# A change to a kernel

A Trainium2 kernel in raw Bass for eight cores. Each change is traced through the code before it is run; then its result is given, and at the end why.

## The inputs

From the reference program:

~~~python
D_MODEL = 2048
BATCH = 8
SEQ = 2048
DEPTH = 1
HEAD_DIM = 64
BLOCK = 128
SWA_WINDOW = 128
SWA_Q_HEADS = (D_MODEL // 2) // HEAD_DIM
SWA_KV_HEADS = max(1, SWA_Q_HEADS // 8)
SWA_GROUP = SWA_Q_HEADS // SWA_KV_HEADS
DIFF_V_DIM = 2 * HEAD_DIM
DIFF_HEADS = (D_MODEL // 2) // DIFF_V_DIM
D_FF = -(-(8 * D_MODEL) // (3 * 256)) * 256
PLE_DIM = 256
EPS = 1e-6
W_SWA_Q = SWA_Q_HEADS * HEAD_DIM
W_SWA_KV = SWA_KV_HEADS * HEAD_DIM
W_DIFF_QK = DIFF_HEADS * 2 * HEAD_DIM
W_DIFF_V = DIFF_HEADS * DIFF_V_DIM
IN_WIDTH = W_SWA_Q + 2 * W_SWA_KV + 2 * W_DIFF_QK + W_DIFF_V
SPLITS = tuple(int(c) for c in np.cumsum([W_SWA_Q, W_SWA_KV, W_SWA_KV, W_DIFF_QK, W_DIFF_QK]))
MIX_WIDTH = W_SWA_Q + W_DIFF_V
kernel_name = "hybrid_swa_sink_diff_attn_block"
def setup_inputs(seed: int = 0) -> dict:
    key = jax.random.key(seed)
    ks = jax.random.split(key, 24)
    f32 = jnp.float32
    def w(k, shape, fan_in):
        return jax.random.normal(k, shape, f32) * (fan_in ** -0.5)
    def gain(k, shape):
        return 1.0 + 0.01 * jax.random.normal(k, shape, f32)
    return {
        "x": jax.random.normal(ks[0], (BATCH, SEQ, D_MODEL), f32),
        "p": jax.random.normal(ks[1], (DEPTH, BATCH, SEQ, PLE_DIM), f32),
        "g_attn": gain(ks[2], (DEPTH, D_MODEL)),
        "w_in": w(ks[3], (DEPTH, D_MODEL, IN_WIDTH), D_MODEL),
        "qn_swa": gain(ks[4], (DEPTH, HEAD_DIM)),
        "kn_swa": gain(ks[5], (DEPTH, HEAD_DIM)),
        "sinks": jax.random.normal(ks[6], (DEPTH, SWA_Q_HEADS), f32),
        "qn_diff": gain(ks[7], (DEPTH, HEAD_DIM)),
        "kn_diff": gain(ks[8], (DEPTH, HEAD_DIM)),
        "lambda_q1": 0.1 * jax.random.normal(ks[9], (DEPTH, HEAD_DIM), f32),
        "lambda_k1": 0.1 * jax.random.normal(ks[10], (DEPTH, HEAD_DIM), f32),
        "lambda_q2": 0.1 * jax.random.normal(ks[11], (DEPTH, HEAD_DIM), f32),
        "lambda_k2": 0.1 * jax.random.normal(ks[12], (DEPTH, HEAD_DIM), f32),
        "g_sub": gain(ks[13], (DEPTH, DIFF_V_DIM)),
        "w_out": w(ks[14], (DEPTH, MIX_WIDTH, D_MODEL), MIX_WIDTH),
        "g_ffn": gain(ks[15], (DEPTH, D_MODEL)),
        "w_gate": w(ks[16], (DEPTH, D_MODEL, D_FF), D_MODEL),
        "w_up": w(ks[17], (DEPTH, D_MODEL, D_FF), D_MODEL),
        "w_down": w(ks[18], (DEPTH, D_FF, D_MODEL), D_FF),
        "g_ple": gain(ks[19], (DEPTH, D_MODEL)),
        "w_ple_gate": w(ks[20], (DEPTH, D_MODEL, D_MODEL), D_MODEL),
        "w_ple_proj": w(ks[21], (DEPTH, PLE_DIM, D_MODEL), PLE_DIM),
        "g_ple_out": gain(ks[22], (DEPTH, D_MODEL)),
    }
~~~

## The kernel

This version passes the check below. Parts that the changes do not touch are left out, as marked.

~~~python
import numpy as np
from contextlib import ExitStack
import concourse.bass as bass
import concourse.mybir as mybir
from concourse.bass_utils import run_bass_kernel_spmd
F32 = mybir.dt.float32
BF16 = mybir.dt.bfloat16
ALU = mybir.AluOpType
AF = mybir.ActivationFunctionType
S = 2048
D = 2048
DFF = 5632
NF = DFF // 128
EPS = 1e-6
NEG = -30000.0
COMPUTE = ('pe', 'act', 'dve', 'pool', 'sp')
class Prog:
    def __init__(self, nc):
        self.nc = nc
        self.engs = {e: [] for e in COMPUTE}
        self.lanes = {e: [] for e in COMPUTE}
        self.res_w = {}
        self.res_r = {}
        self.bar = set()
    def barrier(self):
        self.bar = {(ln, len(lst) - 1) for ln, lst in self.lanes.items() if lst}
    def op(self, eng, fn, reads=(), writes=(), lane=None):
        ln = lane or eng
        if ln not in self.lanes:
            self.lanes[ln] = []
        best = {}
        def need(dl, di):
            if dl not in COMPUTE:
                if dl == ln:
                    return
                di = len(self.lanes[dl]) - 1
            if best.get(dl, -1) < di:
                best[dl] = di
        for r in reads:
            w = self.res_w.get(r)
            if w is not None:
                need(*w)
        for w in writes:
            lw = self.res_w.get(w)
            if lw is not None:
                need(*lw)
            for dl, di in self.res_r.get(w, {}).items():
                need(dl, di)
        for dl, di in self.bar:
            need(dl, di)
        deps = set(best.items())
        idx = len(self.lanes[ln])
        ent = dict(eng=eng, fn=fn, deps=deps, lane=ln, idx=idx, flag=(lane is not None),
                   dma=(lane is not None))
        self.lanes[ln].append(ent)
        self.engs[eng].append(ent)
        for r in reads:
            self.res_r.setdefault(r, {})[ln] = idx
        for w in writes:
            self.res_w[w] = (ln, idx)
            self.res_r[w] = {}
        return (ln, idx)
    def emit(self):
# ... lines 64 to 66 left out
        for eng in COMPUTE:
            for e in self.engs[eng]:
                for (ln, i) in e['deps']:
                    self.lanes[ln][i]['flag'] = True
        for ln, lst in self.lanes.items():
            if lst:
                lst[-1]['flag'] = True
        for ln, lst in self.lanes.items():
            c = 0
            for e in lst:
                if e['flag']:
                    c += 16 if e['dma'] else 1
                e['cnt'] = c
        with ExitStack() as st:
            sems = {}
            for ln, lst in self.lanes.items():
                if lst:
                    sems[ln] = st.enter_context(nc.semaphore("s_" + ln))
            block = st.enter_context(nc.Block())
            totals = {ln: lst[-1]['cnt'] for ln, lst in self.lanes.items() if lst}
            def run(engname, engobj):
                waited = {}
                for e in self.engs[engname]:
                    for (ln, i) in sorted(e['deps']):
                        v = self.lanes[ln][i]['cnt']
                        if waited.get(ln, 0) < v:
                            engobj.wait_ge(sems[ln], v)
                            waited[ln] = v
                    ins = e['fn'](engobj)
                    if e['flag']:
                        ins.then_inc(sems[e['lane']], 16 if e['dma'] else 1)
                if engname == 'sp':
                    for ln, v in totals.items():
                        if waited.get(ln, 0) < v:
                            engobj.wait_ge(sems[ln], v)
            if self.engs['pe']:
                block.tensor(lambda eng: run('pe', eng))
            if self.engs['act']:
                block.scalar(lambda eng: run('act', eng))
            if self.engs['dve']:
                block.vector(lambda eng: run('dve', eng))
            if self.engs['pool']:
                block.gpsimd(lambda eng: run('pool', eng))
            block.sync(lambda eng: run('sp', eng))
C_GATTN, C_GFFN, C_GPLE, C_GPO = 0, 16, 32, 48
C_QNS, C_KNS, C_QND, C_KND, C_GSUB = 64, 65, 66, 67, 68
C_SINK = 69
C_LQ1, C_LK1, C_LQ2, C_LK2 = 77, 141, 205, 269
C_SROW = 333
C_GSROW = 349
NCST = 480
def build_nc():
    nc = bass.Bass("TRN2", target_bir_lowering=False)
    dt_in = lambda n, s, d=F32: nc.dram_tensor(n, s, d, kind="ExternalInput").ap()
    xT = dt_in("xT", [D, S])
    pT = dt_in("pT", [256, S])
    w_in = dt_in("w_in", [17, 128, 16, 256])
    w_out = dt_in("w_out", [8, 128, 16, 256])
    w_gate = dt_in("w_gate", [NF // 2, 128, 16, 256])
    w_up = dt_in("w_up", [NF // 2, 128, 16, 256])
    w_down = dt_in("w_down", [16, 128, NF, 128])
    w_pg = dt_in("w_pg", [8, 128, 16, 256])
    w_pp = dt_in("w_pp", [256, D])
    w_ppT = dt_in("w_ppT", [128, 16, 256])
    cstd = dt_in("cst", [128, NCST])
    tb_swa = dt_in("tb_swa", [128, 4096])
    aug = dt_in("aug", [48, S])
    tb_c = dt_in("tb_c", [128, 256])
    outT = nc.dram_tensor("outT", [D, S], F32, kind="ExternalOutput").ap()
    hbuf = nc.dram_tensor("hbuf", [D, S], F32, kind="Internal").ap()
    ybuf = nc.dram_tensor("ybuf", [D, S], BF16, kind="Internal").ap()
    ubuf = nc.dram_tensor("ubuf", [D, S // 2], BF16, kind="Internal").ap()
    vbuf = nc.dram_tensor("vbuf", [D, S // 2], BF16, kind="Internal").ap()
    ARENA_B = 204 * 1024
    with ExitStack() as st:
        T = lambda name, shape, dt: st.enter_context(nc.sbuf_tensor(name, shape, dt))
        arena = T("arena", [128, ARENA_B // 2], BF16)
        cst = T("cstt", [128, NCST], F32)
        drv = T("drv", [128, 32], F32)
        ones_f = T("ones_f", [128, 128], F32)
        blk_b = T("blk_b", [128, 128], BF16)
        cb = T("cb", [128, 256], BF16)
        est = T("est", [128, 16], F32)
        sm = T("sm", [128, 64], F32)
        psall = st.enter_context(nc.psum_tensor("psall", [128, 4096], F32))
        ps = [psall[:, i * 512:(i + 1) * 512] for i in range(8)]
        p = Prog(nc)
        PSR = ['ps%d' % i for i in range(8)]
        class Arena:
            def __init__(self):
                self.off = 0
            def reset(self):
                self.off = 0
            def alloc(self, shape, dt):
                esz = 2 if dt == BF16 else 4
                n = int(np.prod(shape[1:]))
                nb = n * esz
                assert nb % 4 == 0
# ... lines 165 to 174 left out
        A = Arena()
        def alloc_at(off, shape, dt):
            sv = A.off
            A.off = off
            v = A.alloc(shape, dt)
            A.off = sv
            return v
        def MM(out, lhsT, rhs, start, stop, reads, writes, skip=False):
            p.op('pe', lambda e: e.matmul(out, lhsT=lhsT, rhs=rhs, start=start, stop=stop, skip_group_check=skip),
                 reads, writes)
        def TP(out, in_, reads, writes):
            p.op('pe', lambda e: e.transpose(out, in_, cb[:, 128:256]), list(reads) + ['cb'], writes)
        def psb(i):
            return ps[i].bitcast(BF16)
        smc = [0]
        def sm_next():
            i = smc[0] % 16
            smc[0] += 1
            return sm[:, i * 4:i * 4 + 4], 'sm%d' % i
        def bcast(ap, n):
            return bass.AP(ap.tensor, ap.offset, [list(ap.ap[0]), [1, 4], [0, n]])
        def ACT(out, in_, func, reads, writes, **kw):
            p.op('act', lambda e: e.activation(out=out, in_=in_, func=func, **kw), reads, writes)
        def TT(out, in0, in1, op, reads, writes, eng='dve'):
            p.op(eng, lambda e: e.tensor_tensor(out=out, in0=in0, in1=in1, op=op), reads, writes)
        def STT(out, in0, scalar, in1, op0, op1, reads, writes):
            p.op('dve', lambda e: e.scalar_tensor_tensor(out=out, in0=in0, scalar=scalar, in1=in1, op0=op0, op1=op1),
                 reads, writes)
        def TS(out, in0, s1, s2, op0, op1, reads, writes):
            p.op('dve', lambda e: e.tensor_scalar(out=out, in0=in0, scalar1=s1, scalar2=s2, op0=op0, op1=op1),
                 reads, writes)
        def DMA(eng, out, in_, reads, writes, lane):
            p.op(eng, lambda e: e.dma_start(out=out, in_=in_), reads, writes, lane=lane)
        class Buf:
            def __init__(self, offkb, shape, dt):
                self.off = int(offkb * 1024)
                esz = 2 if dt == BF16 else 4
                self.esz = esz
                self.shape = shape
                self.ap = alloc_at(self.off, shape, dt)
                self.nb = int(np.prod(shape[1:])) * esz
                self.row = int(np.prod(shape[2:])) if len(shape) > 2 else 0
            def pages(self, lo=0, hi=None):
                hi = self.nb // self.esz if hi is None else hi
                a = self.off + lo * self.esz
                z = self.off + hi * self.esz
                return [('pg', i) for i in range(a // 1024, (z + 1023) // 1024)]
            def all(self):
                return self.pages()
            def cols(self, c0, c1):
                return self.ap[:, c0:c1], self.pages(c0, c1)
            def at(self, i, c0=0, c1=None):
                c1 = self.row if c1 is None else c1
                return self.ap[:, i, c0:c1], self.pages(i * self.row + c0, i * self.row + c1)
        class BRing:
            def __init__(self, name, bufs):
                self.name, self.bufs, self.i = name, bufs, 0
            def next(self):
                k = self.i % len(self.bufs)
                self.i += 1
                return self.bufs[k], "d_%s%d" % (self.name, k)
        DMA('sp', cst[:], cstd, [], ['cst'], 'd_cst')
        DMA('pool', cb[:], tb_c, [], ['cb'], 'd_cb')
        maskb = cb[:, 0:128]
        p.op('dve', lambda e: e.memset(ones_f[:], 1.0), [], ['ones_f'])
        p.op('dve', lambda e: e.memset(blk_b[:], 0.0), [], ['blk_b'])
        p.op('dve', lambda e: e.memset(blk_b[0:64, 0:64], 1.0), [], ['blk_b'])
        p.op('dve', lambda e: e.memset(blk_b[64:128, 64:128], 1.0), [], ['blk_b'])
        TS(drv[:, 0:1], cst[:, C_QNS:C_QNS + 1], 0.125, None, ALU.mult, ALU.bypass, ['cst'], ['drv'])
        TS(drv[:, 1:2], cst[:, C_QND:C_QND + 1], 0.125, None, ALU.mult, ALU.bypass, ['cst'], ['drv'])
        lam_b = Buf(118, [128, 128], F32)
        lam_t = lam_b.ap
        TT(lam_t[:, 0:64], cst[:, C_LQ1:C_LQ1 + 64], cst[:, C_LK1:C_LK1 + 64], ALU.mult, ['cst'], lam_b.all())
        TT(lam_t[:, 64:128], cst[:, C_LQ2:C_LQ2 + 64], cst[:, C_LK2:C_LK2 + 64], ALU.mult, ['cst'], lam_b.all())
        p.op('dve', lambda e: e.reduce_sum(out=drv[:, 12:13], in_=lam_t[:, 0:64], axis=mybir.AxisListType.X),
             lam_b.all(), ['drv'])
        p.op('dve', lambda e: e.reduce_sum(out=drv[:, 13:14], in_=lam_t[:, 64:128], axis=mybir.AxisListType.X),
             lam_b.all() + ['drv'], ['drv'])
        ACT(drv[:, 14:16], drv[:, 12:14], AF.Exp, ['drv'], ['drv'])
        ACT(est[:], cst[:, C_SROW:C_SROW + 16], AF.Exp, ['cst'], ['est'])
        TT(drv[:, 3:4], drv[:, 15:16], drv[:, 14:15], ALU.subtract, ['drv'], ['drv'])
        TS(drv[:, 3:4], drv[:, 3:4], -0.2, None, ALU.add, ALU.bypass, ['drv'], ['drv'])
        TS(cst[:, C_GSROW:C_GSROW + 128], cst[:, C_GSROW:C_GSROW + 128], 0.8, None, ALU.mult, ALU.bypass,
           ['cst'], ['gs'])
        XPC = [Buf(142 + 8 * i, [128, 4, 512], F32) for i in range(6)]
        uT = Buf(0, [128, 16, S], BF16)
# ... lines 261 to 264 left out
        tbl = Buf(152, [128, 8, 512], F32)
        yst_r = BRing('yst', [Buf(168 + 4 * i, [128, 4, 512], BF16) for i in range(2)])
        e_r = BRing('e', [Buf(176 + i, [128, 512], BF16) for i in range(6)])
        ta_r = BRing('ta', [Buf(182 + 2 * i, [128, 512], F32) for i in range(3)])
        yk_r = BRing('yk', [Buf(188 + i, [128, 512], BF16) for i in range(2)])
        sqn_r = BRing('sqn', [Buf(190 + 2 * i, [128, 512], F32) for i in range(2)])
        hi_r = BRing('hi', [Buf(194 + i, [128, 512], BF16) for i in range(2)])
        lo_r = BRing('lo', [Buf(196 + i, [128, 512], BF16) for i in range(2)])
        rt_r = BRing('rt', [Buf(198 + 2 * i, [128, 512], F32) for i in range(3)])
        dq = [[Buf(88 + 16 * s_ + 4 * m, [128, S], BF16) for m in range(2)] for s_ in range(2)]
        dk = [[Buf(96 + 16 * s_ + 4 * m, [128, S], BF16) for m in range(2)] for s_ in range(2)]
        vd = [Buf(o, [128, 16, 130], BF16) for o in (142, 147, 120, 125)]
        at_r = BRing('at', [Buf(o, [128, 4, 128], F32) for o in (130, 132)])
        od_r = BRing('od', [Buf(o, [128, 4, 128], F32) for o in (134, 168)])
        sqd_b = Buf(170, [128, 4, 128], F32)
        ytk_r = BRing('ytk', [Buf(o, [128, 4, 128], BF16) for o in (172, 173)])
        ys_r = BRing('ys', [Buf(o, [128, 512], BF16) for o in (174, 175, 182)])
        clk = [0.0]
        dfr = []
        busy = [False]
        def pe(ns):
            clk[0] += ns
            run_dfr()
        def run_dfr(force=False):
            if busy[0]:
                return
            busy[0] = True
            while dfr:
                i = min(range(len(dfr)), key=lambda a: dfr[a][0])
                if dfr[i][0] > clk[0] and not force:
                    break
                dfr.pop(i)[1]()
            busy[0] = False
        def later(ns, fn):
            dfr.append((clk[0] + ns, fn))
        sct = [0]
        pend = set()
        sbo = []
        def sbank():
            if sbo:
                return sbo[0]
            b = sct[0] % 3
            sct[0] += 1
            return b
        fil = []
        crd = [0.0]
        def fill(ns):
            crd[0] += ns
            while fil and crd[0] > 0:
                t0 = clk[0]
                c, fn = fil.pop(0)
                fn()
                pe(c)
                crd[0] -= clk[0] - t0
        def fill_all():
            crd[0] = 0.0
            while fil:
                c, fn = fil.pop(0)
                fn()
                pe(c)
        def fil_cost():
            return sum(c for c, _ in fil) * 1.1
        wtl = {}
        def wload(i, rd=()):
            if i < 17:
                wtl[i] = wB[i % 3]
                DMA('pool', wB[i % 3].ap, w_in[i], rd, wB[i % 3].all(), 'd_wB%d' % (i % 3))
        pct = [0]
        pbanks = [[7, 3, 4, 5, 6]]
        def pbank():
            b = pbanks[0][pct[0] % len(pbanks[0])]
            pct[0] += 1
            assert ('bank', b) not in pend
            return b
        def qk_chunk(wi, c0, tc, dsts, gcol):
            st_ = {}
            out = []
            def mm(k):
                if k == 0:
                    st_['b'] = pbank()
                b = st_['b']
                wap, wpg = wtl[wi].at(k, c0, c0 + 128)
                uap, upg = uT.at(k, tc * 512, tc * 512 + 512)
                assert (k, tc) in normed
                MM(ps[b], wap, uap, k == 0, k == 15, wpg + upg, [PSR[b]])
                if k == 15:
                    post()
            def post():
                b = st_['b']
                for d in dsts:
                    pend.update(d[3])
                pend.add(('bank', b))
                sq, _ = sqn_r.next()
                ACT(sq.ap, ps[b], AF.Square, [PSR[b]], sq.all())
                def split():
                    hi, _ = hi_r.next()
                    lo, _ = lo_r.next()
                    if cast_eng[0] == 'act':
                        ACT(hi.ap, sq.ap, AF.Copy, sq.all(), hi.all())
                    else:
                        p.op('dve', lambda e: e.tensor_copy(out=hi.ap, in_=sq.ap), sq.all(), hi.all())
                    TT(lo.ap, sq.ap, hi.ap, ALU.subtract, sq.all() + hi.all(), lo.all(), eng='pool')
                    def ss():
                        s_ = sbank()
                        rt, _ = rt_r.next()
                        MM(ps[s_], blk_b[:], hi.ap, True, False, ['blk_b'] + hi.all(), [PSR[s_]])
                        MM(ps[s_], blk_b[:], lo.ap, False, True, ['blk_b'] + lo.all(), [PSR[s_]])
                        clk[0] += 432
                        ACT(rt.ap, ps[s_], AF.Ln, [PSR[s_]], rt.all(), scale=1.0 / 64, bias=EPS)
                        ACT(rt.ap, rt.ap, AF.Exp, rt.all(), rt.all(), scale=-0.5)
                        def fin():
                            for (r0, r1, dap, dpg) in dsts:
                                STT(dap, ps[b][r0:r1, :], gcol[r0:r1, :], rt.ap[r0:r1, :], ALU.mult, ALU.mult,
                                    [PSR[b], 'drv', 'cst'] + rt.all(), dpg)
                                pend.difference_update(dpg)
                            pend.discard(('bank', b))
                            if st_.get('after'):
                                st_['after']()
                        later(900, fin)
                    later(T_SS, ss)
                later(T_SPLIT, split)
            for k in range(16):
                out.append((216, lambda k=k: mm(k)))
            return out, st_
        def v_chunk(wi, nb, ncol, tb0, dsts):
            st_ = {}
            out = []
            def mm(i, k):
                if i == 0 and k == 0:
                    st_['b'] = pbank()
                b = st_['b']
                tb = tb0 + i
                uap, upg = uT.at(k, tb * 128, tb * 128 + 128)
                wap, wpg = wtl[wi].at(k, nb, nb + ncol)
                MM(ps[b][:, i * ncol:(i + 1) * ncol], uap, wap, k == 0, k == 15, wpg + upg, [PSR[b]])
                if i == 512 // ncol - 1 and k == 15:
                    src = ps[b].rearrange("p (a b) -> p a b", a=512 // ncol, b=ncol)
                    for (c0, w, dap, dpg) in dsts:
                        p.op('dve', lambda e, dap=dap, sv=src[:, :, c0:c0 + w]: e.tensor_copy(out=dap, in_=sv),
                             [PSR[b]], dpg)
            for i in range(512 // ncol):
                for k in range(16):
                    out.append((ncol * 0.43, lambda i=i, k=k: mm(i, k)))
            return out
        def done(wi):
            return [(0, lambda: wload(wi + 3))]
        def bsub(buf, a0, a1, c0, c1):
            return buf.ap[:, a0:a1, c0:c1], buf.pages(a0 * buf.row, (a1 - 1) * buf.row + c1)
        T_SPLIT, T_SS = 800, 4300
        cast_eng = ['act']
        xv = xT.rearrange("(kc p) s -> p kc s", p=128)
        accD = Buf(104, [128, 512], F32)
        accP = Buf(106, [128, 512], F32)
        sqx_r = BRing('sqx', [Buf(108 + 2 * i, [128, 512], F32) for i in range(4)])
        rtx = Buf(116, [128, 512], F32)
        normed = set()
        def x_load(i, rd=()):
            if i < 16:
                tc, pc = i // 4, i % 4
                b = XPC[i % 6]
                DMA('sp', b.ap, xv[:, pc * 4:(pc + 1) * 4, tc * 512:(tc + 1) * 512], rd, b.all(), 'd_x%d' % (i % 6))
        def stats(tc, pc):
            b = XPC[(tc * 4 + pc) % 6]
            for kk in range(4):
                k = pc * 4 + kk
                xa, xp = b.at(kk)
                acc, eng = (accD, 'dve') if k % 2 == 0 else (accP, 'pool')
                if k < 2:
                    ACT(acc.ap, xa, AF.Square, xp, acc.all())
                else:
                    sq, _ = sqx_r.next()
                    ACT(sq.ap, xa, AF.Square, xp, sq.all())
                    TT(acc.ap, acc.ap, sq.ap, ALU.add, acc.all() + sq.all(), acc.all(), eng=eng)
        def stats_fin(tc):
            s_ = sbank()
            MM(ps[s_], ones_f[:], accD.ap, True, False, ['ones_f'] + accD.all(), [PSR[s_]])
            MM(ps[s_], ones_f[:], accP.ap, False, True, ['ones_f'] + accP.all(), [PSR[s_]])
            ACT(rtx.ap, ps[s_], AF.Ln, [PSR[s_]], rtx.all(), scale=1.0 / D, bias=EPS)
            ACT(rtx.ap, rtx.ap, AF.Exp, rtx.all(), rtx.all(), scale=-0.5)
        def norm_x(tc, k0, k1):
            for k in range(k0, k1):
                normed.add((k, tc))
                i = tc * 4 + k // 4
                xa, xp = XPC[i % 6].at(k % 4)
                ua, up = uT.at(k, tc * 512, tc * 512 + 512)
                STT(ua, xa, cst[:, C_GATTN + k:C_GATTN + k + 1], rtx.ap, ALU.mult, ALU.mult, xp + rtx.all() + ['cst'], up)
                if k % 4 == 3:
                    x_load(i + 6)
        for i in range(4):
            x_load(i)
        x_load(4, XPC[3].all())
        x_load(5, XPC[3].all())
        for g in range(2):
            zr = kpg[g]
            p.op('dve', lambda e, a=zr[0].ap[64:128, :]: e.memset(a, 0.0), [], zr[0].all())
            p.op('dve', lambda e, a=zr[1].ap[0:64, :]: e.memset(a, 0.0), [], zr[1].all())
            p.op('pool', lambda e, a=vag[g].ap[:, :, 64:66]: e.memset(a, 1.0), [], vag[g].all())
        stats(0, 0)
        wload(0, XPC[1].all())
        stats(0, 1)
        stats(0, 2)
        stats(0, 3)
        wload(1, XPC[3].all())
        stats_fin(0)
        norm_x(0, 0, 16)
        wload(2, XPC[4].all())
        for tc in range(4):
            t0, t1 = tc * 512, tc * 512 + 512
            ka, kpg_ = kpg[0][0].cols(t0, t1)
            kb, kpgb = kpg[1][1].cols(t0, t1)
            kc, st_k = qk_chunk(0, 0, tc, [(0, 64, ka[0:64, :], kpg_), (64, 128, kb[64:128, :], kpgb)],
                                cst[:, C_KNS:C_KNS + 1])
            def dup(t0=t0, t1=t1, tc=tc):
                for g, (r0, r1) in ((0, (0, 64)), (1, (64, 128))):
                    sa, sp_ = kpg[g][g].cols(t0, t1)
                    da, dp = kpg[g][1 - g].cols(t0, t1)
                    q0, q1 = (64, 128) if g == 0 else (0, 64)
                    DMA('sp', da[q0:q1, :], sa[r0:r1, :], sp_, dp, 'd_kd%d' % ((tc * 2 + g) % 4))
            st_k['after'] = dup
            jobs = [kc]
            jobs.append(v_chunk(0, 128, 128, tc * 4,
                                [(g * 64, 64) + bsub(vag[g], tc * 4, tc * 4 + 4, 0, 64) for g in range(2)]))
            for qi in range(4):
                qa, qp_ = uq[0].at(qi, t0, t1)
                jobs.append(qk_chunk(1 + qi // 2, (qi % 2) * 128, tc, [(0, 128, qa, qp_)], drv[:, 0:1])[0])
            if tc < 3:
                for pc, dl in enumerate((0, 1500, 5000, 8000)):
                    later(dl, lambda pc=pc, tc=tc: stats(tc + 1, pc))
                later(11500, lambda tc=tc: stats_fin(tc + 1))
                for k in range(16):
                    later(12500 + 600 * k, lambda k=k, tc=tc: norm_x(tc + 1, k, k + 1))
            if tc == 3:
                DMA('sp', tbl.ap, tb_swa.rearrange("p (a b) -> p a b", a=8, b=512), [], tbl.all(), 'd_tbl')
            for ji, jb in enumerate(jobs):
                for c, fn in jb:
                    fn()
                    pe(c)
                if tc == 3 and ji in (1, 3, 5):
                    wload(3 + ji // 2)
        ybuf_v = ybuf.rearrange("(kc p) s -> p kc s", p=128)
        def spread(total, attn, bnd):
            return max(0.0, (total - bnd) / attn)
        pct[0] = 0
        pbanks[0] = [3, 4, 5]
        def swa_group(g):
            total = fil_cost() * 1.0
            ratio = total / (31 * 2 * (216 + 112) + 16 * 240)
            q = []
            ytk = {}
            yst = {}
            def front(n, par, kb):
                s_ = sbank()
                ka, kp_ = kpg[g][par].cols(kb * 128, kb * 128 + 128)
                qa, qp_ = uq[g].ap[:, :, n * 128:(n + 1) * 128], [x for i in range(4) for x in uq[g].at(i, n * 128, n * 128 + 128)[1]]
                assert not pend.intersection(kp_ + qp_)
                MM(ps[s_], ka, qa, True, True, kp_ + qp_, [PSR[s_]])
                ta, _ = ta_r.next()
                tb_, tp = tbl.at((0 if kb == n else 1) * 4 + g * 2 + par)
                TT(ta.ap, ps[s_], tb_, ALU.add, [PSR[s_]] + tp, ta.all())
                et, _ = e_r.next()
                ACT(et.ap, ta.ap, AF.Exp, ta.all(), et.all())
                pe(216)
                fill(ratio * 216)
                return et
            def back(n, par, kb, et):
                ob = 6 + par
                assert ('bank', ob) not in pend
                for i in range(4):
                    ea, ep = et.cols(i * 128, i * 128 + 128)
                    va, vp = vag[g].at(kb, 0, 65)
                    MM(ps[ob][:, i * 128:i * 128 + 65], ea, va, i == 0 and kb == max(n - 1, 0), kb == n, ep + vp,
                       [PSR[ob]], skip=True)
                pe(112)
                fill(ratio * 112)
                if kb != n:
                    return
                O = ps[ob].rearrange("p (a b) -> p a b", a=4, b=128)
                d4, dr = sm_next()
                r4, rr = sm_next()
                TT(d4, O[:, :, 64], est[:, (g * 2 + par) * 4:(g * 2 + par) * 4 + 4], ALU.add, [PSR[ob], 'est'], [dr])
                p.op('dve', lambda e: e.reciprocal(out=r4, in_=d4), [dr], [rr])
                if par == 0:
                    ytk[n] = yk_r.next()[0]
                    assert not pend.intersection(ytk[n].all())
                    pend.update(ytk[n].all())
                yt = ytk[n]
                ya = yt.ap.rearrange("p (a b c) -> p a b c", a=4, b=2, c=64)[:, :, par, :]
                TT(ya, O[:, :, 0:64], bcast(r4, 64), ALU.mult, [PSR[ob], rr], yt.all())
                if par == 1:
                    later(1100, lambda: tpose(n, yt))
            def tpose(n, yt):
                s_ = sbank()
# ... lines 557 to 561 left out
                if n % 4 == 0:
                    yst['t'] = yst_r.next()
                yb, yl = yst['t']
                c0 = (n % 4) * 128
                ACT(yb.ap[:, :, c0:c0 + 128], psb(s_)[:, 0:512].rearrange("p (a b) -> p a b", a=4, b=128), AF.Copy,
                    [PSR[s_]], yb.all())
                if n % 4 == 3:
                    n0 = (n - 3) * 128
                    DMA('sp', ybuf_v[:, g * 4:(g + 1) * 4, n0:n0 + 512], yb.ap, yb.all(),
                        [('ybuf', g * 4 + i, n // 4) for i in range(4)], yl)
            for n in range(16):
                for par in range(2):
                    for kb in ((n - 1, n) if n > 0 else (n,)):
                        q.append((n, par, kb, front(n, par, kb)))
                        if len(q) > 3:
                            back(*q.pop(0))
            while q:
                back(*q.pop(0))
            fill_all()
        for wi in (3, 4):
# ... lines 582 to 588 left out
        def head_set_init(s_, then):
            ts = [dq[s_][0], dk[s_][0], dq[s_][1], dk[s_][1]]
            for i, t in enumerate(ts):
                later(300 + 4500 * i, lambda t=t: p.op('pool', lambda e, a=t.ap: e.memset(a, 0.0), [], t.all()))
            later(300 + 4500 * 4, then)
        def head_aug(h):
            s_ = h % 2
            for m, r in ((0, 64), (1, 0)):
                DMA('pool', dk[s_][m].ap[r:r + 3, :], aug_v[h, 0], [], dk[s_][m].all(), 'd_augk%d' % m)
                DMA('pool', dq[s_][m].ap[r:r + 3, :], aug_v[h, 1], [], dq[s_][m].all(), 'd_augq%d' % m)
        def head_qk(h, wi):
            s_ = h % 2
            out = []
            for tc in range(4):
                for (tl, c0, gc) in ((dq[s_], 0, drv[:, 1:2]), (dk[s_], 128, cst[:, C_KND:C_KND + 1])):
                    d = []
                    for m in range(2):
                        a, pg = tl[m].cols(tc * 512, tc * 512 + 512)
                        d.append((m * 64, m * 64 + 64, a[m * 64:m * 64 + 64, :], pg))
                    out += qk_chunk(wi, c0, tc, d, gc)[0]
            return out + done(wi)
        def pair_v(pr, wi, half):
            out = []
            for j in range(half * 4, half * 4 + 4):
                ds = []
                for hh in range(2):
                    ds.append((hh * 128, 128) + bsub(vd[(pr % 2) * 2 + hh], j * 2, j * 2 + 2, 0, 128))
                out += v_chunk(wi, 0, 256, j * 2, ds)
            if half == 1:
                out += done(wi)
            return out
        def v_ones(pr):
            for hh in range(2):
                t = vd[(pr % 2) * 2 + hh]
                p.op('pool', lambda e, a=t.ap[:, :, 128:130]: e.memset(a, 1.0), [], t.all())
        gsr = cst[:, C_GSROW:C_GSROW + 128]
        gs_bc = bass.AP(gsr.tensor, gsr.offset, [list(gsr.ap[0]), [0, 4], [1, 128]])
        def diff_head(h, direct=None, hook=None, dbl=False):
            slope = 2.0 ** (-(h + 1))
            s_ = h % 2
            V = vd[((h // 2) % 2) * 2 + h % 2]
            BND = 1600.0
            attn = 2 * sum((512 - max(0, j - 4 * c) * 128) * 0.84 for c in range(4) for j in range(4 * c + 4))
            ratio = max(0.0, (fil_cost() - 8 * BND) / attn)
            OB = [(psall[:, b0 * 512:(b0 + 2) * 512].rearrange("p (a b) -> p a b", a=4, b=256), b0) for b0 in (6, 4)]
            q = []
            ats = {}
            def front(c, m, j):
                jk = max(0, j - 4 * c)
                N = 512 - jk * 128
# ... lines 639 to 651 left out
            def back(c, m, j, et):
# ... lines 653 to 655 left out
                PO = [PSR[ob], PSR[ob + 1]]
# ... lines 657 to 662 left out
                N = (4 - jk) * 128
# ... lines 664 to 681 left out
                def fin1():
                    ACT(s4, s4, AF.Ln, [sr], [sr], scale=1.0 / 128, bias=EPS)
                    ACT(s4, s4, AF.Exp, [sr], [sr], scale=-0.5)
                    later(1200, fin2)
                def fin2():
                    yt, _ = ytk_r.next()
                    assert not pend.intersection(yt.all())
                    pend.update(yt.all())
                    TT(od.ap, od.ap, bcast(s4, 128), ALU.mult, od.all() + [sr], od.all())
                    TT(yt.ap, od.ap, gs_bc, ALU.mult, od.all() + ['gs'], yt.all())
                    later(3500, lambda: fin3(yt))
# ... lines 693 to 733 left out
            def gmm(m, k):
                assert ('bank', b) not in pend
                lw, lp = wpT.at(k, m * 128, m * 128 + 128)
                rw, rp = wpT.at(k)
                MM(ps[b][:, m * 256:m * 256 + 256], lw, rw, k == 0, k == 15, lp + rp, [PSR[b]])
            def gev():
                g3 = ps[b].rearrange("p (a b) -> p a b", a=2, b=256)
                p.op('dve', lambda e: e.tensor_copy(out=ghi.ap, in_=g3), [PSR[b]], ghi.all())
                TT(glo.ap, g3, ghi.ap, ALU.subtract, [PSR[b]] + ghi.all(), glo.all())
            def tmm(tc, mt, i):
                kt, gt = i // 2, (ghi, glo)[i % 2]
                gw, gp = gt.at(kt, mt * 128, mt * 128 + 128)
                pa, pp = pT_g.at(kt, tc * 512, tc * 512 + 512)
                MM(ps[b], gw, pa, i == 0, i == 3, gp + pp, [PSR[b]])
            def tev(tc, mt):
                pa, pp = pT_g.at(mt, tc * 512, tc * 512 + 512)
                d = pss[tc] if mt == 0 else ptmp
                TT(d.ap, ps[b], pa, ALU.mult, [PSR[b]] + pp, d.all())
                if mt == 1:
                    TT(pss[tc].ap, pss[tc].ap, ptmp.ap, ALU.add, pss[tc].all() + ptmp.all(), pss[tc].all(), eng='pool')
# ... lines 754 to 767 left out
        VW = {1: 7, 2: 10, 3: 13}
        QW = [5, 8, 9, 11, 12, 14, 15, 16]
# ... lines 770 to 782 left out
        HT = S // 2
# ... lines 784 to 791 left out
        def ldw(ring, src):
            bt, ln = ring.next()
            DMA('pool', bt.ap, src, [], bt.all(), ln)
            return bt
        def ones_rstd(acc_ap, acc_pg, bank, out_ap, out_pg):
            MM(ps[bank][:], ones_f[:], acc_ap, True, True, ['ones_f'] + acc_pg, [PSR[bank]])
            ACT(out_ap, ps[bank][:], AF.Ln, [PSR[bank]], out_pg, scale=1.0 / D, bias=EPS)
            ACT(out_ap, out_ap, AF.Exp, out_pg, out_pg, scale=-0.5)
# ... lines 800 to 814 left out
        def ld_x(i):
            n, pr = i // 2, i % 2
            bt, ln = xc_r.next()
            DMA('sp', bt.ap, xT[n * 128:(n + 1) * 128, pr * HT:(pr + 1) * HT], [], bt.all(), ln)
            xq.append(bt)
# ... lines 820 to 822 left out
        def y_load(k0, k1):
            rd = [('ybuf', k, c) for k in range(k0, k1) for c in range(4)]
            assert all(r in p.res_w for r in rd)
            DMA('sp', yT.ap[:, k0:k1, :], yv[:, k0:k1, :], rd, yT.pages(k0 * S, k1 * S), 'd_yT%d' % (k0 // 2))
        def hook6(c):
            if c == 0:
                wq.append(ldw(wC, w_out[0]))
                for i in range(3):
                    ld_x(i)
        def hook7(c):
            if c == 0:
                for k0 in range(0, 14, 2):
                    y_load(k0, k0 + 2)
            if c == 3:
                y_load(14, 15)
            if c == 1:
                wq.append(ldw(wC, w_out[1]))
# ... lines 840 to 860 left out
                def oproj(k, pr_, bb_):
                    wap, wpg = wt.at(k, (n % 2) * 128, (n % 2) * 128 + 128)
                    for t in range(2):
                        c0 = (2 * pr_ + t) * 512
                        yap, ypg = yT.at(k, c0, c0 + 512)
                        MM(ps[bb_[t]][:], wap, yap, k == 0, k == 15, wpg + ypg, [PSR[bb_[t]]])
# ... lines 867 to 939 left out
            def ld_h1(n):
                bt, ln = h1_r.next()
                DMA('sp', bt.ap, hbuf[n * 128:(n + 1) * 128, hf * HT:(hf + 1) * HT], [('hbuf', n, hf)], bt.all(), ln)
                hq.append((bt, ln))
# ... lines 944 to 1005 left out
        def ld_h3(i):
            n, hf = order[i]
            bt, ln = h3_r.next()
            DMA('sp', bt.ap, hbuf[n * 128:(n + 1) * 128, hf * HT:(hf + 1) * HT], [('hbuf', n, hf)], bt.all(), ln)
            hq.append(bt)
        for i in range(4):
            ld_h3(i)
        for i, (n, hf) in enumerate(order):
# ... lines 1014 to 1031 left out
            for t in range(2):
                for kc in range(2):
                    wap, wpg = wpp.at(kc, n * 128, n * 128 + 128)
                    pap, ppg = pTb.at(kc, hf * HT + t * 512, hf * HT + t * 512 + 512)
                    MM(ps[eb[t]][:], wap, pap, kc == 0, kc == 1, wpg + ppg, [PSR[eb[t]]])
            ht = hq.pop(0)
            ot, ol = o3_r.next()
            for t in range(2):
                ra, rp = rstd2.cols(hf * HT + t * 512, hf * HT + t * 512 + 512)
                r3, r3p = rstd3.cols(hf * HT + t * 512, hf * HT + t * 512 + 512)
                ha, hp = ht.cols(t * 512, t * 512 + 512)
                oa, opg = ot.cols(t * 512, t * 512 + 512)
                sg, _ = sg_r.next()
                tt, _ = tt_r.next()
                TT(sg.ap, ps[gb[t]][:], ra, ALU.mult, [PSR[gb[t]]] + rp, sg.all())
                ACT(sg.ap, sg.ap, AF.Sigmoid, sg.all(), sg.all())
                STT(tt.ap, ps[eb[t]][:], cst[:, C_GPO + n:C_GPO + n + 1], r3, ALU.mult, ALU.mult,
                    [PSR[eb[t]], 'cst'] + r3p, tt.all())
                TT(tt.ap, tt.ap, sg.ap, ALU.mult, sg.all() + tt.all(), tt.all())
                TT(oa, tt.ap, ha, ALU.add, tt.all() + hp, opg, eng='pool')
                if i == 31:
                    DMA('sp', outT[n * 128:(n + 1) * 128, hf * HT + t * 512:hf * HT + t * 512 + 512], oa, opg,
                        [('out', n, hf, t)], ol)
            if i < 31:
                DMA('sp', outT[n * 128:(n + 1) * 128, hf * HT:(hf + 1) * HT], ot.ap, ot.all(), [('out', n, hf)], ol)
        p.emit()
    return nc
def _tables():
    k = np.arange(128, dtype=np.float32)[:, None]
    q = np.arange(128, dtype=np.float32)[None, :]
    sl_swa = np.asarray([2.0 ** (-8.0 * (h + 1) / 16) for h in range(16)], dtype=np.float32)
    sl_d = np.asarray([2.0 ** (-8.0 * (h + 1) / 8) for h in range(8)], dtype=np.float32)
    tb_swa = np.zeros((128, 2, 2, 2, 4, 128), np.float32)
    for kind in range(2):
        dist = (q - k) if kind == 0 else (q - k + 128.0)
        valid = (dist >= 0) & (dist < 128)
        for g in range(2):
            for par in range(2):
                for i in range(4):
                    H = 8 * g + 2 * i + par
                    tb_swa[:, kind, g, par, i, :] = np.where(valid, -sl_swa[H] * dist, NEG).astype(np.float32)
    aug = np.zeros((8, 2, 3, S), np.float32)
    t = np.arange(S)
    for h in range(8):
        aug[h, 0, 0] = sl_d[h] * (t % 128)
# ... lines 1077 to 1080 left out
        aug[h, 1, 2] = -sl_d[h] * 128.0 * ((t // 128) % 4)
    tb_c = np.concatenate([np.where(q - k >= 0, 1.0, 0.0), np.eye(128)], axis=1).astype(np.float32)
    return (tb_swa.reshape(128, 4096), aug.reshape(48, S), tb_c)
def _pack_consts(g_attn, g_ffn, g_ple, g_ple_out, qn_swa, kn_swa, qn_diff, kn_diff, g_sub, sinks, lq1, lk1, lq2, lk2):
    c = np.zeros((128, NCST), np.float32)
    c[:, C_GATTN:C_GATTN + 16] = g_attn.reshape(16, 128).T
    c[:, C_GFFN:C_GFFN + 16] = g_ffn.reshape(16, 128).T
    c[:, C_GPLE:C_GPLE + 16] = g_ple.reshape(16, 128).T
    c[:, C_GPO:C_GPO + 16] = g_ple_out.reshape(16, 128).T
    c[:, C_QNS] = np.tile(qn_swa, 2)
    c[:, C_KNS] = np.tile(kn_swa, 2)
    c[:, C_QND] = np.tile(qn_diff, 2)
    c[:, C_KND] = np.tile(kn_diff, 2)
# ... lines 1094 to 1103 left out
    c[:, C_LQ1:C_LQ1 + 64] = lq1[None, :]
    c[:, C_LK1:C_LK1 + 64] = lk1[None, :]
    c[:, C_LQ2:C_LQ2 + 64] = lq2[None, :]
    c[:, C_LK2:C_LK2 + 64] = lk2[None, :]
    return c
def _blocks(w, nc):
    k, n = w.shape
    return np.ascontiguousarray(w.reshape(k // 128, 128, n // nc, nc).transpose(2, 1, 0, 3))
def _w_in_cols():
    r = lambda a, n: list(range(a, a + n))
    cols = r(1024, 256) + r(0, 1024)
    qk = lambda h: r(1280 + h * 128, 128) + r(2304 + h * 128, 128)
    vv = lambda pr: r(3328 + pr * 256, 256)
    cols += vv(0) + qk(0) + vv(1) + qk(1) + qk(2) + vv(2) + qk(3) + qk(4) + vv(3) + qk(5) + qk(6) + qk(7)
    return np.asarray(cols)
def kernel(x, p, g_attn, w_in, qn_swa, kn_swa, sinks, qn_diff, kn_diff,
           lambda_q1, lambda_k1, lambda_q2, lambda_k2, g_sub, w_out,
           g_ffn, w_gate, w_up, w_down, g_ple, w_ple_gate, w_ple_proj, g_ple_out):
    f = lambda a: np.ascontiguousarray(np.asarray(a, dtype=np.float32))
    x = f(x)
    p = f(p)
    cst = _pack_consts(f(g_attn)[0], f(g_ffn)[0], f(g_ple)[0], f(g_ple_out)[0], f(qn_swa)[0], f(kn_swa)[0],
                       f(qn_diff)[0], f(kn_diff)[0], f(g_sub)[0], f(sinks)[0], f(lambda_q1)[0], f(lambda_k1)[0],
                       f(lambda_q2)[0], f(lambda_k2)[0])
    tb_swa, aug, tb_c = _tables()
    shared = {
        "w_in": _blocks(f(w_in)[0][:, _w_in_cols()], 256), "w_out": _blocks(f(w_out)[0], 256), "w_gate": _blocks(f(w_gate)[0], 256),
        "w_up": _blocks(f(w_up)[0], 256), "w_down": _blocks(f(w_down)[0], 128),
        "w_pg": _blocks(f(w_ple_gate)[0], 256), "w_pp": f(w_ple_proj)[0],
        "w_ppT": _blocks(np.ascontiguousarray(f(w_ple_proj)[0].T), 256)[0],
        "cst": cst, "tb_swa": tb_swa, "aug": aug, "tb_c": tb_c,
    }
    in_maps = []
    for b in range(8):
        m = dict(shared)
        m["xT"] = np.ascontiguousarray(x[b].T)
        m["pT"] = np.ascontiguousarray(p[0, b].T)
        in_maps.append(m)
    nc = build_nc()
    res = run_bass_kernel_spmd(nc, in_maps, core_ids=list(range(8)))
    out = np.stack([np.ascontiguousarray(np.asarray(r["outT"]).T) for r in res.results], axis=0)
    return out.astype(np.float32)
~~~

## The check

Each version is built for the chip and then run in the instruction-level simulator with its race detector on. The run must end, and the outputs must be finite and agree with the reference within bounds. A version can fail by a data race, a semaphore race, a deadlock, NaN or inf, wrong values, a read of memory that it has not written, or a refusal by the build. The simulator fills memory that was never written with NaN and refuses most reads of bytes that still belong to an earlier tile. The race detector takes semaphore waits and drains, with what follows from them, as order. Queue order serves between TensorE's matmuls and transposes, except in the row-tile case below; on another engine it does not order a compute instruction's write after an earlier compute instruction's read, whatever the distance. It also counts as data races, when nothing orders them, two engines on one PSUM bank and 32-partition quadrant, reads included; two matmuls from different row tiles of one tiling mode into one bank and quadrant; and two Pool instructions in which different Q7 cores both read or both write the same 16 partitions, the cores being counted from each operand's start partition. A wait on an engine's compute instruction covers its earlier compute instructions. Most reads of SBUF or PSUM bytes last written under another tensor's name are refused, padding included.

## Change 1, to the kernel above

~~~diff
--- before.py
+++ after.py
@@ -119,6 +119,7 @@
     nc = bass.Bass("TRN2", target_bir_lowering=False)
     dt_in = lambda n, s, d=F32: nc.dram_tensor(n, s, d, kind="ExternalInput").ap()
     xT = dt_in("xT", [D, S])
+    xN = dt_in("xN", [S, D // 2])
     pT = dt_in("pT", [256, S])
     w_in = dt_in("w_in", [17, 128, 16, 256])
     w_out = dt_in("w_out", [8, 128, 16, 256])
@@ -298,12 +299,13 @@
         def later(ns, fn):
             dfr.append((clk[0] + ns, fn))
         sct = [0]
+        NSB = [2]
         pend = set()
         sbo = []
         def sbank():
             if sbo:
                 return sbo[0]
-            b = sct[0] % 3
+            b = sct[0] % NSB[0]
             sct[0] += 1
             return b
         fil = []
@@ -435,6 +437,45 @@
                     sq, _ = sqx_r.next()
                     ACT(sq.ap, xa, AF.Square, xp, sq.all())
                     TT(acc.ap, acc.ap, sq.ap, ALU.add, acc.all() + sq.all(), acc.all(), eng=eng)
+        xn_r = BRing('xn', [Buf(112 + 4 * i, [128, 1024], F32) for i in range(2)])
+        sqh_r = BRing('sqh', [Buf(108 + 2 * i, [128, 512], F32) for i in range(2)])
+        dgx = Buf(106, [128, 4, 128], F32)
+        xnq = []
+        def xn_load(tc, b):
+            t, ln = xn_r.next()
+            DMA('sp', t.ap, xN[tc * 512 + b * 128:tc * 512 + b * 128 + 128, :], [], t.all(), ln)
+            xnq.append(t)
+        ssx = {}
+        def stats_tok(tc, b):
+            if b == 0:
+                ssx[tc] = sm_next()
+            s4, sr = ssx[tc]
+            t = xnq.pop(0)
+            ACT(t.ap, t.ap, AF.Square, t.all(), t.all() + [sr], accum_out=s4[:, b:b + 1])
+            if b < 2:
+                xn_load(tc, b + 2)
+            elif tc < 3:
+                xn_load(tc + 1, b - 2)
+        def stats_feat(tc, pc):
+            b = XPC[(tc * 4 + pc) % 6]
+            for kk in range(4):
+                xa, xp = b.at(kk)
+                if pc == 0 and kk == 0:
+                    ACT(accD.ap, xa, AF.Square, xp, accD.all())
+                else:
+                    sq, _ = sqh_r.next()
+                    ACT(sq.ap, xa, AF.Square, xp, sq.all())
+                    TT(accD.ap, accD.ap, sq.ap, ALU.add, accD.all() + sq.all(), accD.all())
+        def stats_end(tc):
+            s4, sr = ssx[tc]
+            idn = cb[:, 128:256]
+            idb = bass.AP(idn.tensor, idn.offset, [list(idn.ap[0]), [0, 4], [1, 128]])
+            TT(dgx.ap, bcast(s4, 128), idb, ALU.mult, [sr, 'cb'], dgx.all())
+            rt, _ = rt_r.next()
+            MM(ps[2], ones_f[:], accD.ap, True, False, ['ones_f'] + accD.all(), [PSR[2]])
+            MM(ps[2], ones_f[:], dgx.ap.rearrange("p a b -> p (a b)"), False, True, ['ones_f'] + dgx.all(), [PSR[2]])
+            ACT(rt.ap, ps[2], AF.Ln, [PSR[2]], rt.all(), scale=1.0 / D, bias=EPS)
+            ACT(ps[2], rt.ap, AF.Exp, rt.all(), [PSR[2]], scale=-0.5)
         def stats_fin(tc):
             s_ = sbank()
             MM(ps[s_], ones_f[:], accD.ap, True, False, ['ones_f'] + accD.all(), [PSR[s_]])
@@ -447,7 +488,10 @@
                 i = tc * 4 + k // 4
                 xa, xp = XPC[i % 6].at(k % 4)
                 ua, up = uT.at(k, tc * 512, tc * 512 + 512)
-                STT(ua, xa, cst[:, C_GATTN + k:C_GATTN + k + 1], rtx.ap, ALU.mult, ALU.mult, xp + rtx.all() + ['cst'], up)
+                if tc == 0:
+                    STT(ua, xa, cst[:, C_GATTN + k:C_GATTN + k + 1], rtx.ap, ALU.mult, ALU.mult, xp + rtx.all() + ['cst'], up)
+                else:
+                    STT(ua, ps[2], cst[:, C_GATTN + k:C_GATTN + k + 1], xa, ALU.mult, ALU.mult, xp + [PSR[2], 'cst'], up)
                 if k % 4 == 3:
                     x_load(i + 6)
         for i in range(4):
@@ -456,8 +500,8 @@
         x_load(5, XPC[3].all())
         for g in range(2):
             zr = kpg[g]
-            p.op('dve', lambda e, a=zr[0].ap[64:128, :]: e.memset(a, 0.0), [], zr[0].all())
-            p.op('dve', lambda e, a=zr[1].ap[0:64, :]: e.memset(a, 0.0), [], zr[1].all())
+            later(3000 + 6000 * g, lambda z=zr[0]: p.op('dve', lambda e: e.memset(z.ap[64:128, :], 0.0), [], z.all()))
+            later(6000 + 6000 * g, lambda z=zr[1]: p.op('dve', lambda e: e.memset(z.ap[0:64, :], 0.0), [], z.all()))
             p.op('pool', lambda e, a=vag[g].ap[:, :, 64:66]: e.memset(a, 1.0), [], vag[g].all())
         stats(0, 0)
         wload(0, XPC[1].all())
@@ -488,9 +532,14 @@
                 qa, qp_ = uq[0].at(qi, t0, t1)
                 jobs.append(qk_chunk(1 + qi // 2, (qi % 2) * 128, tc, [(0, 128, qa, qp_)], drv[:, 0:1])[0])
             if tc < 3:
-                for pc, dl in enumerate((0, 1500, 5000, 8000)):
-                    later(dl, lambda pc=pc, tc=tc: stats(tc + 1, pc))
-                later(11500, lambda tc=tc: stats_fin(tc + 1))
+                if tc == 0:
+                    xn_load(1, 0)
+                    xn_load(1, 1)
+                for pc, dl in enumerate((0, 1500)):
+                    later(dl, lambda pc=pc, tc=tc: stats_feat(tc + 1, pc))
+                for b in range(4):
+                    later(4000 + 1900 * b, lambda b=b, tc=tc: stats_tok(tc + 1, b))
+                later(11500, lambda tc=tc: stats_end(tc + 1))
                 for k in range(16):
                     later(12500 + 600 * k, lambda k=k, tc=tc: norm_x(tc + 1, k, k + 1))
             if tc == 3:
@@ -506,6 +555,7 @@
             return max(0.0, (total - bnd) / attn)
         pct[0] = 0
         pbanks[0] = [3, 4, 5]
+        NSB[0] = 3
         def swa_group(g):
             total = fil_cost() * 1.0
             ratio = total / (31 * 2 * (216 + 112) + 16 * 240)
@@ -1137,6 +1187,7 @@
     for b in range(8):
         m = dict(shared)
         m["xT"] = np.ascontiguousarray(x[b].T)
+        m["xN"] = np.ascontiguousarray(x[b][:, 1024:])
         m["pT"] = np.ascontiguousarray(p[0, b].T)
         in_maps.append(m)
     nc = build_nc()
~~~

### Trace

1. Hunks in order.
- New DRAM input `xN`, [2048, 1024] fp32.
- `sbank()` cycles over `NSB[0]` = 2 banks (0, 1) instead of 3.
- New buffers: `xn_r` (112–116, 116–120 KiB), `sqh_r` (108–110, 110–112), `dgx` (106–108). New functions `xn_load`, `stats_tok`, `stats_feat`, `stats_end`. New lanes `d_xn0`, `d_xn1`. PSUM bank 2.
- `norm_x` for tc > 0 reads `ps[2]` in place of `rtx`.
- The four `kpg` zeroing memsets are deferred to clk 3000, 6000, 9000, 12000.
- The tc loop schedules the new functions.
- `NSB[0] = 3` before the SWA phase.
- The host passes `x[b][:, 1024:]`.

2. Arithmetic. Do the halves cover 2048 features? `stats_feat(tc, pc)` with pc = 0, 1 squares k = 0..7, features 0..1023. `xN` holds features 1024..2047, token on the partition, so `s4[p, b]` is the sum for token b·128+p. `dgx[p, a, c] = s4[p, a]·ident[p, c]`; the ones matmul puts `s4[c, a]` in column a·128+c, the matching token. The two matmuls on `ps[2]` carry start True then False and cover the whole bank. The `Ln` scale is 1/D. The sum is complete, and `(rstd·g)·x` equals the earlier product.

3. Aliasing in SBUF. `dgx` overlays `accP`, `sqh_r` overlays `sqx_r[0..1]`, `xn0` overlays `sqx_r[2..3]`, `xn1` overlays `rtx` (116–118) and `lam_b` (118). All are views of the tensor `arena` and are tracked by `('pg', i)`. `xn_load(1, 1)` is traced at tc = 0, after `norm_x(0, 0, 16)`; `for dl, di in self.res_r.get(w, {}).items(): need(dl, di)` makes it wait for the last DVE reader of `rtx`, which also covers the earlier `lam_b` reductions. `norm_x` reads `rtx` only under `if tc == 0`. `accP` was last read by the PE in `stats_fin(0)`, and the `dgx` write waits on that read.

4. The xn ring. Load order and slots: (1,0)→0, (1,1)→1, (1,2)→0, (1,3)→1, (2,0)→0 … (3,3)→1; twelve loads, twelve pops, first in first out. In `stats_tok(3, 2)` and `(3, 3)` the test `tc < 3` fails, so nothing more is loaded. Each load in `stats_tok` is traced after the ACT that writes `t.all()` and waits for it. `need` sets `di` to the lane's last entry at trace time; that is the load of this slot, as the next one is traced after the ACT. Values on `d_xn0`: 16, 32, … 96, each increment after the first behind an ACT that waited on the previous value. One DMA is in flight per semaphore.

5. The accumulator output. `s4[:, b:b+1]` is fp32 [128, 1] in `sm`. `sm_next()` gives slots 0, 1, 2 for tc = 1, 2, 3; each column is written once before `stats_end` reads it through `[sr, 'cb']`. The four ACTs are chained by the write of `sr`. Does the accumulator start from zero at each instruction? The Trainium skill ("ScalarE activation tables") says only that results are added along the free dim into the engine's accumulator; it does not say when it is cleared. No column is accumulated over two instructions here. The in-place `Square` has identical input and output patterns.

6. Bank 2. With `NSB = [2]` and `pbanks` = [7, 3, 4, 5, 6], no other code touches bank 2 in this phase. Chain for tc = 1: matmuls write `ps2`; ACT `Ln` reads; ACT `Exp` writes `ps2`, waiting on the PE and on its own `Ln`; sixteen STTs read, each waiting on the `Exp`. For tc = 2 the start matmul waits on the last STT through `res_r`. No two engines meet on the bank unordered. The ACT write is fp32, a 4-byte type as the Trainium skill ("PSUM — Partial Sum Buffer") requires, and the STT has one PSUM tensor input. The next group opens with start True, so the ACT-written data is overwritten.

7. Trace time. One tc costs 16·216 = 3456 for k, 64·55 = 3523 for v, 4·3456 = 13824 for q: 20803, plus 432 per `ss`, about five, near 22960. `norm_x(tc+1, 15)` is due at 12500 + 9000 = 21500, inside the trip, so `assert (k, tc) in normed` holds and all reads of `ps[2]` are traced before the next `stats_end`. `norm_x(3, ·)` ends during tc = 2, long before `NSB[0] = 3`. After that `sbank` may return 2, and the matmul waits on the last STT.

8. Extra `rt_r.next()`. Can the three-slot ring hand out a slot whose `fin` is not yet traced? `fin` follows its `ss` by 900; `ss` calls lie about 3456 or more apart. One extra take between an `ss` and its `fin` uses the next slot, and the old slot returns only on the third take. In `stats_end` both uses of `rt` are traced at once. Two score banks suffice as well: `ss` traces matmuls and `Ln` together.

9. XPC slots. `stats_feat(1, ·)` reads i = 4, 5, loaded in the prologue; `stats_feat(2, ·)` reads i = 8, 9, loaded at k = 11, 15 of `norm_x(0)`; `stats_feat(3, ·)` reads i = 12, 13, loaded at k = 11, 15 of `norm_x(1)` in trip 0. All loads precede their readers in trace order.

10. Deferred memsets. The definition of `kpg` is in left-out lines. `clk` is 0 when they are queued, since `pe` first runs in the tc loop. The memsets clear `kpg[0][0][64:128]` at 3000, `kpg[0][1][0:64]` at 6000, `kpg[1][0][64:128]` at 9000, `kpg[1][1][0:64]` at 12000. The k chunk of tc = 0: `post` at clk 3240, `split` near 4040, `ss` near 8400 (+432), `fin` near 9800. `fin` writes `kpg[0][0][0:64]` and `kpg[1][1][64:128]`; `dup` then writes `kpg[0][1][64:128]` and `kpg[1][0][0:64]`. The 12000 memset comes after `fin`, but on partitions 0:64 of `kpg[1][1]`, while the data sit in 64:128. None of the four cleared halves is a data half, so nothing is erased. Ordering: the late memset writes `z.all()`, so it waits on the STT and on the `dup` DMA reader (`d_kd1`); that DMA waits only on the earlier STT, so no cycle forms. The first full read of `kpg` is in `front`, after trip 3.

11. Do the later memsets clash with other data in the `kpg` pages? Their position is unprinted; any alias carried by `Buf` pages would be ordered by the tracker, and the k data written there from clk 9800 already demands that the region be free.

12. Removed work. For tc ≥ 1 the Pool additions into `accP` go, and with them only waits on `accP` and `sqx_r`. `stats_fin` is now called for tc = 0 only. Every dependency points to an earlier traced entry and each engine runs in trace order, so a wait cycle cannot arise. The TT for `dgx` has an fp32 and a bf16 SBUF input, both starting at partition 0, with three-dimensional patterns; `cb` is ordered by `d_cb`.

13. Weighing. No certain fault was found. The riskiest new access is the ScalarE write into `ps[2]` followed by VectorE reads and the next matmul group; it is closed by `xp + [PSR[2], 'cst']` in the STT and `[PSR[2]]` as the write of the `Exp`. The residual risks are the accumulator's start value and builder handling of `accum_out`. The forecast is a pass.

Verdict before the run: it passes the check (chance of passing: 80 in 100).

### Result

The version passed the check. It also gave the right result on a Trainium2 chip.

## Why change 1 passed

A near version failed with a data race:

~~~text
RaceCondition: Serialization hazard (Pool instruction with Q7 core 4 writing SBUF partitions 64-79 then Pool instruction with Q7 core 0 writing SBUF partitions 64-79): the earlier instruction is Pool instruction #15 and engine Pool is only synchronized with Pool instructions through #14 when the current instruction issues; two Q7 cores both reading, or both writing, the same 16 SBUF partitions at the same time can corrupt data and hang the Pool engine (seen on trn2 hardware). Make the Pool engine wait for the earlier instruction's completion before it issues the current one.
Earlier instruction:
[cut]
~~~

From that version to this one:

~~~diff
--- before.py
+++ after.py
@@ -501,6 +501,6 @@
         for g in range(2):
             zr = kpg[g]
-            later(3000 + 6000 * g, lambda z=zr[0]: p.op('pool', lambda e: e.memset(z.ap[64:128, :], 0.0), [], z.all()))
-            later(6000 + 6000 * g, lambda z=zr[1]: p.op('pool', lambda e: e.memset(z.ap[0:64, :], 0.0), [], z.all()))
+            later(3000 + 6000 * g, lambda z=zr[0]: p.op('dve', lambda e: e.memset(z.ap[64:128, :], 0.0), [], z.all()))
+            later(6000 + 6000 * g, lambda z=zr[1]: p.op('dve', lambda e: e.memset(z.ap[0:64, :], 0.0), [], z.all()))
             p.op('pool', lambda e, a=vag[g].ap[:, :, 64:66]: e.memset(a, 1.0), [], vag[g].all())
         stats(0, 0)
~~~

The weak place was the four deferred `kpg` memsets. Two of them start at partition 64, as in `e.memset(z.ap[64:128, :], 0.0)`. On `'pool'` the check counts Q7 cores from each operand's start partition, so core 0 writes partitions 64-79 there, while a full-height Pool write gives them to core 4. That is the message's pair: core 4 in Pool instruction #15, then core 0. The later instruction is one of these memsets, since moving them off Pool is the only difference from the version that passed. The earlier is cut; it is likely the last `eng='pool'` addition into `accP` in `stats(0, 3)`, traced before the first memset: each such addition waits on the one before it, which fits a Pool synchronized only through #14. `Prog.op` orders only shared resource names and pages, and the message shows Pool synchronized only through #14.

The rule comes from the check and the message, which reports it seen on trn2. The Trainium skill ("GPSIMD Engine Reference") agrees that consecutive Pool instructions are no barrier between cores.

`p.op('dve', ...)` keeps it right: VectorE has no Q7 cores, and `z.all()` orders each memset against the `fin` STT and the `dup` DMAs. Those additions and the Pool subtract in `split` also stand in the passing kernel, safe because they and the `vag` memset span all 128 partitions. The near version on the chip: not run.

The trace in hindsight. Step 10 decided it: the memsets clear only non-data halves and are page-ordered. It never noted that the two that start at partition 64 must stay off Pool unless a wait or an explicit drain orders them after the earlier full-height Pool instruction, the near version's fault, and the next full-height one after them. Step 6 closed bank 2.

Two timings are off. Step 7 counts about five `ss` in a trip, near 22960; trip 0 has three and ends near 22099, still after the 21500 at which `norm_x(1, 15)` is due, so its conclusion stands. Step 10 has "`fin` near 9800". `split` runs at clk 4061, `ss` at 8491, and `later(900, fin)` after +432 is due at 9823, firing at 10003; step 11 repeats 9800. The order against the 9000 and 12000 memsets is unchanged.

Steps 10 and 11 rested on the left-out `kpg` definition. The simulator pass settles the build's handling of `accum_out`; the chip result settles the accumulator's start value for these inputs.

To carry over. When a memset or write that starts at a nonzero partition, such as `[64:128]`, is deferred among other work, check its engine. On Pool it needs a wait or an explicit drain between it and the earlier full-height Pool instruction, and again before the next full-height one, which page-based dependency tracking does not supply when the two share no page; on VectorE that hazard does not arise.
